# A change to a kernel

A Trainium2 kernel in Tile for eight cores. Each change is traced through the code before it is run; then its result is given, and at the end why.

## The inputs

From the reference program:

~~~python
D_MODEL = 1024
BATCH = 1
SEQ = 512
DEPTH = 1
CHUNK = 64
MEM_LEN = 256
MIX_DIM = D_MODEL
GLA_HEADS = 4
GLA_DV = MIX_DIM // 2 // GLA_HEADS
GLA_DK = GLA_DV // 2
GLA_GATE_RANK = 16
GLA_TAU = 16.0
SB_HEADS = 8
SB_HD = MIX_DIM // 2 // SB_HEADS
SB_BLOCK = 128
MEM_HEADS = 4
MEM_HD = D_MODEL // MEM_HEADS
N_EXPERTS = 32
TOP_K = 4
D_EXPERT = D_MODEL
SWIGLU_LIMIT = 7.0
SWIGLU_ALPHA = 1.702
EXPERT_BLOCK = 128
EPS = 1e-5
Q_G = GLA_HEADS * GLA_DK
V_G = GLA_HEADS * GLA_DV
SB_W = SB_HEADS * SB_HD
IN_SPLITS = (Q_G, Q_G, V_G, GLA_GATE_RANK, V_G, SB_W, SB_W, SB_W)
IN_DIM = sum(IN_SPLITS)
IN_OFFSETS = tuple(int(v) for v in np.cumsum(IN_SPLITS)[:-1])
kernel_name = "hybrid_gla_stickbreak_moe_block"
_drawn_inputs = setup_float32
def setup_float32(seed: int = 0) -> dict:
    key = jax.random.key(0)
    ks = jax.random.split(key, 24)
    def nrm(k, shape, scale):
        return jax.random.normal(k, shape, jnp.float32) * scale
    def gain(k, shape):
        return 1.0 + 0.05 * jax.random.normal(k, shape, jnp.float32)
    L = DEPTH
    return {
        'x': nrm(ks[0], (BATCH, SEQ, D_MODEL), 1.0),
        'mem': nrm(ks[1], (BATCH, MEM_LEN, D_MODEL), 1.0),
        'g_mix': gain(ks[2], (L, D_MODEL)),
        'w_in': nrm(ks[3], (L, D_MODEL, IN_DIM), D_MODEL ** -0.5),
        'w_gla_gate': nrm(ks[4], (L, GLA_GATE_RANK, Q_G), GLA_GATE_RANK ** -0.5),
        'b_gla_gate': nrm(ks[5], (L, Q_G), 0.5),
        'g_gla_head': gain(ks[6], (L, GLA_DV)),
        'w_out': nrm(ks[7], (L, MIX_DIM, D_MODEL), MIX_DIM ** -0.5),
        'g_mem_q': gain(ks[8], (L, D_MODEL)),
        'g_mem_kv': gain(ks[9], (L, D_MODEL)),
        'w_mq': nrm(ks[10], (L, D_MODEL, MEM_HEADS * MEM_HD), D_MODEL ** -0.5),
        'w_mk': nrm(ks[11], (L, D_MODEL, MEM_HEADS * MEM_HD), D_MODEL ** -0.5),
        'w_mv': nrm(ks[12], (L, D_MODEL, MEM_HEADS * MEM_HD), D_MODEL ** -0.5),
        'w_mo': nrm(ks[13], (L, MEM_HEADS * MEM_HD, D_MODEL), (MEM_HEADS * MEM_HD) ** -0.5),
        'g_ffn': gain(ks[14], (L, D_MODEL)),
        'w_router': nrm(ks[15], (L, D_MODEL, N_EXPERTS), D_MODEL ** -0.5),
        'b_router': nrm(ks[16], (L, N_EXPERTS), 0.01),
        'w_gu': nrm(ks[17], (L, N_EXPERTS, D_MODEL, 2 * D_EXPERT), D_MODEL ** -0.5),
        'b_gu': nrm(ks[18], (L, N_EXPERTS, 2 * D_EXPERT), 0.02),
        'w_down': nrm(ks[19], (L, N_EXPERTS, D_EXPERT, D_MODEL), D_EXPERT ** -0.5),
        'b_down': nrm(ks[20], (L, N_EXPERTS, D_MODEL), 0.02),
        'g_final': gain(ks[21], (D_MODEL,)),
    }
def setup_float32(seed=0):
    import zlib
    import numpy as np
    out = dict(_drawn_inputs(seed))
    spreads = {}
    factors = {'b_gu': 5.846, 'b_down': 6.682}
    for name, (base, spread) in spreads.items():
        noise = np.random.default_rng([zlib.crc32(name.encode()), seed]).standard_normal(out[name].shape)
        drawn = base * np.exp(spread * noise) if base else spread * noise
        out[name] = __import__('jax').numpy.asarray(drawn.astype(out[name].dtype))
    for name, factor in factors.items():
        out[name] = (out[name] * factor).astype(out[name].dtype)
    return out
def setup_inputs():
    return {k: jnp.asarray(v).astype(jnp.bfloat16) for k, v in setup_float32(0).items()}
~~~

## The kernel

This version passes the check below. Lines that stand in the diff are not repeated here, as marked.

~~~python
import concourse.bass as bass
import concourse.tile as tile
from concourse import mybir
ACT = mybir.ActivationFunctionType
OP = mybir.AluOpType
AX = mybir.AxisListType
BF = mybir.dt.bfloat16
F32 = mybir.dt.float32
I32 = mybir.dt.int32
GROUPS = [list(range(8))]
CAP = 96
EPS = 1e-5
STAGE = None
# ... lines 14 to 19 stand in the diff
        "b_gu": (None, c, None),
        "w_down": (None, c, None, None),
    }
def kernel(tc, ins, outs):
    nc = tc.nc
    out = outs[0]
# ... lines 26 to 32 stand in the diff
    const = st.enter_context(tc.tile_pool(name="const", bufs=1, side="left"))
    wexp = st.enter_context(tc.tile_pool(name="wexp", bufs=1, side="left"))
    psum = st.enter_context(tc.tile_pool(name="psum", bufs=8, space=bass.MemoryType.PSUM))
    def ps(shape=None, dt=F32):
        t = psum.tile([128, 512] if dt == F32 else [128, 1024], dt, tag="b", name="b")
        return t
    ident = const.tile([128, 128], BF, name="ident")
    G.memset(ident[:], 0.0)
    G.affine_select(out=ident[:], in_=ident[:], pattern=[[-1, 128]], compare_op=OP.not_equal, fill=1.0, base=0, channel_multiplier=1)
    trin = const.tile([128, 128], BF, name="trin")
    G.memset(trin[:], -1.0)
    G.affine_select(out=trin[:], in_=trin[:], pattern=[[-1, 128]], compare_op=OP.is_ge, fill=0.0, base=0, channel_multiplier=1)
    negm = const.tile([128, 128], BF, name="negm")
    G.memset(negm[:], 0.0)
    G.affine_select(out=negm[:], in_=negm[:], pattern=[[1, 128]], compare_op=OP.is_gt, fill=-1e30, base=0, channel_multiplier=-1)
    gt = const.tile([128, 128], BF, name="gt")
    G.memset(gt[:], -1.0 / 16)
    G.affine_select(out=gt[:], in_=gt[:], pattern=[[-1, 128]], compare_op=OP.is_gt, fill=0.0, base=0, channel_multiplier=1)
    G.memset(gt[64:128, 0:64], 0.0)
    ustr = const.tile([128, 128], BF, name="ustr")
    G.memset(ustr[:], 1.0)
    G.affine_select(out=ustr[:], in_=ustr[:], pattern=[[1, 128]], compare_op=OP.is_gt, fill=0.0, base=0, channel_multiplier=-1)
    nones = const.tile([128, 128], BF, name="nones")
    V.memset(nones[:], -1.0)
    ones = const.tile([128, 128], BF, name="ones")
    V.memset(ones[:], 1.0)
    ind = const.tile([128, 2], BF, name="ind")
    V.memset(ind[:], 0.0)
    V.memset(ind[0:64, 0:1], -1.0 / 16)
    V.memset(ind[64:128, 1:2], -1.0 / 16)
    fold = const.tile([128, 128], F32, name="fold")
    G.memset(fold[:], 0.0)
    for b in (0, 64, -64):
        G.affine_select(out=fold[:], in_=fold[:], pattern=[[-1, 128]], compare_op=OP.not_equal, fill=1.0, base=b, channel_multiplier=1)
    selb = const.tile([128, 16], F32, name="selb")
    V.tensor_reduce(out=selb[:], in_=ident[:].rearrange("q (r p) -> q p r", r=8), axis=AX.X, op=OP.add)
    sel = const.tile([128, 4, 64], BF, name="sel")
    V.memset(sel[:], 0.0)
    for j in range(4):
        V.tensor_copy(sel[:, j, j * 16:(j + 1) * 16], selb[:])
    ioti = const.tile([128, CAP], I32, name="ioti")
    G.iota(ioti[:], pattern=[[1, CAP]], base=0, channel_multiplier=0)
    iota = const.tile([128, CAP], BF, name="iota")
    V.tensor_copy(iota[:], ioti[:])
    mhalf = const.tile([128, 1], F32, name="mhalf")
# ... lines 78 to 86 stand in the diff
    bdn = const.tile([32, 1024], BF, name="bdn")
    dense = ExitStack()
    dp = dense.enter_context(tc.tile_pool(name="dense", bufs=1, side="left"))
    mid = ExitStack()
    bp = mid.enter_context(tc.tile_pool(name="mid", bufs=1, side="right"))
    def dtile(shape, dt, name, tag=None):
        return dp.tile(shape, dt, name=name, tag=tag or name)
# ... lines 94 to 253 stand in the diff
    for c in range(4):
        mm(pd[0:64, 256 + 2 * c:258 + 2 * c], spg[:, c, :], ind[:])
    fdec = dtile([128, 256], F32, "fdec")
    S.activation(out=fdec[:], in_=pd[:, 0:256], func=ACT.Exp)
# ... lines 258 to 291 stand in the diff
    sq = dtile([128, 512], BF, "sq")
# ... lines 293 to 312 stand in the diff
        mm(pk[:, 0:256], wmk[:, k, :], mT[:, k, :], k == 0, k == 7)
    for mt in range(2):
        for k in range(8):
            mm(pk[:, 256 + mt * 128:384 + mt * 128], mT[:, k, mt * 128:(mt + 1) * 128], wmv[:, k, :], k == 0, k == 7)
    S.copy(out=kv[:], in_=pk[:])
    kvR = btile([128, 8, 512], BF, "kvR")
    with tc.collective(replica_groups=GROUPS, shared_outs=[kvR[:]], sems=1) as cc:
        (rs,) = cc.sems
        inc = cc.remote_dma_broadcast_einops(kvR[:], kv[:], remote_sem=rs, repeat="R p f -> S p R f")
        cc.wait_inc(rs, inc, acquire=[kvR[:]])
# ... lines 323 to 336 stand in the diff
        ss = bp.tile([128, 1], F32, tag="ss", name="ss", bufs=4)
        S.activation(out=junk[:], in_=xt[:], func=ACT.Square, accum_out=ss[:])
        pf = ps()
        mm(pf[:, 0:1], fold[:], ss[:])
        r = const.tile([128, 1], F32, name=nm)
        V.tensor_scalar(out=r[:], in0=pf[:, 0:1], scalar1=1.0 / 1024, scalar2=EPS, op0=OP.mult, op1=OP.add)
        G.tensor_tensor(out=r[:], in0=r[:], in1=mhalf[:], op=OP.pow)
        return r
    def transp(src, nm):
        p = ps(dt=BF)
        for c in range(4):
            T.transpose(p[:, c * 128:(c + 1) * 128], src[:, c * 128:(c + 1) * 128], ident[:])
# ... lines 349 to 355 stand in the diff
    h2 = btile([128, 512], BF, "h2")
    V.scalar_tensor_tensor(out=h2[:], in0=x2[:], scalar=r2[:], in1=gmq[:], op0=OP.mult, op1=OP.mult)
    h2T = transp(h2, "h2T")
    pq = ps()
    for jt in range(8):
        for k in range(8):
            mm(pq[:, jt * 64:(jt + 1) * 64], wmq[:, k, jt * 128:(jt + 1) * 128], h2T[:, k % 4, k // 4, :], k == 0, k == 7)
    qmT = btile([128, 8, 64], BF, "qmT")
    S.activation(out=qmT[:], in_=pq[:].rearrange("p (j t) -> p j t", j=8), func=ACT.Copy, scale=1.0 / 16)
    pS = ps()
    for i in range(2):
        for kk in range(2):
            for hp in range(2):
                jt = 2 * (hp * 2 + i) + kk
                mm(pS[hp * 64:(hp + 1) * 64, i * 256:(i + 1) * 256], qmT[:, jt, :], kvR[:, jt, 0:256], kk == 0, kk == 1, skip=True)
    nmx = btile([128, 2], F32, "nmx")
    V.tensor_reduce(out=nmx[:], in_=pS[:].rearrange("p (i m) -> p i m", i=2), axis=AX.X, op=OP.max, negate=True)
    pe = btile([128, 2, 256], BF, "pe")
    ls = btile([128, 2], F32, "ls")
    for i in range(2):
        S.activation(out=pe[:, i, :], in_=pS[:, i * 256:(i + 1) * 256], func=ACT.Exp, bias=nmx[:, i:i + 1], accum_out=ls[:, i:i + 1])
    V.reciprocal(out=ls[:], in_=ls[:])
    pn = btile([128, 2, 256], BF, "pn")
    for i in range(2):
        V.tensor_scalar(out=pn[:, i, :], in0=pe[:, i, :], scalar1=ls[:, i:i + 1], scalar2=None, op0=OP.mult)
    pp = ps(dt=BF)
    for i in range(2):
        for mt in range(2):
            o_ = (i * 2 + mt) * 128
            T.transpose(pp[:, o_:o_ + 128], pn[:, i, mt * 128:(mt + 1) * 128], ident[:])
    pT = btile([128, 4, 128], BF, "pT")
    S.copy(out=pT[:], in_=pp[:, 0:512].rearrange("p (a t) -> p a t", a=4))
    pv = ps()
    for jt in range(8):
        hd_ = jt // 2
        hp, i = hd_ // 2, hd_ % 2
        for mt in range(2):
# ... lines 393 to 399 stand in the diff
        d = btile([128, 512], BF, "dump")
        V.tensor_copy(d[:], x3[:])
        evac_dump(d[:], 0, 128, 512)
        d2 = btile([128, 512], BF, "dump2")
        V.tensor_copy(d2[:], x2[:])
        evac_dump(d2[:], 128, 128, 512)
        late.close()
        mid.close()
        st.close()
        return
    r3 = rstd_of(x3, "r3")
    h3f = btile([128, 512], F32, "h3f")
    V.scalar_tensor_tensor(out=h3f[:], in0=x3[:], scalar=r3[:], in1=gff[:], op0=OP.mult, op1=OP.mult)
    h3 = btile([128, 512], BF, "h3")
    S.copy(out=h3[:], in_=h3f[:])
    with tc.collective(replica_groups=GROUPS, shared_outs=[hall[:]], sems=1) as cc:
        (rs,) = cc.sems
        inc = cc.remote_dma_broadcast_einops(hall[:], h3[:], remote_sem=rs, repeat="R (a p) f -> S (R p) a f", sizes={"a": 8})
        cc.wait_inc(rs, inc, acquire=[hall[:]])
    h3l = btile([128, 512], BF, "h3l")
    V.tensor_tensor(out=h3l[:], in0=h3f[:], in1=h3[:], op=OP.subtract)
    hTh = transp(h3, "hTh")
    hTl = transp(h3l, "hTl")
    pl = ps()
    for k in range(8):
        mm(pl[0:64, 0:32], hTh[:, k % 4, k // 4, :], wr[:, k, :], k == 0, False)
    for k in range(8):
        mm(pl[0:64, 0:32], hTl[:, k % 4, k // 4, :], wr[:, k, :], False, False)
    mm(pl[0:64, 0:32], ones[0:1, 0:64], br[:], False, True)
    lg = btile([64, 32], F32, "lg")
    V.tensor_copy(lg[:], pl[0:64, 0:32])
    top = btile([64, 8], F32, "top")
    V.max(out=top[:], in_=lg[:])
    nt = btile([64, 1], F32, "nt")
    V.tensor_scalar(out=nt[:], in0=top[:, 0:1], scalar1=-1.0, scalar2=None, op0=OP.mult)
    eg = btile([64, 32], F32, "eg")
    S.activation(out=eg[:], in_=lg[:], func=ACT.Exp, bias=nt[:])
    em = btile([64, 32], F32, "em")
    gs = btile([64, 1], F32, "gs")
    V.scalar_tensor_tensor(out=em[:], in0=lg[:], scalar=top[:, 3:4], in1=eg[:], op0=OP.is_ge, op1=OP.mult, accum_out=gs[:])
    V.reciprocal(out=gs[:], in_=gs[:])
    gates = btile([64, 32], F32, "gates")
    V.tensor_scalar(out=gates[:], in0=em[:], scalar1=gs[:], scalar2=None, op0=OP.mult)
    with tc.collective(replica_groups=GROUPS, shared_outs=[gall[:]], sems=1) as cc:
        (rs,) = cc.sems
        inc = cc.remote_dma_broadcast_einops(gall[:], gates[:], remote_sem=rs, rearrange="R (j p) (S e) -> S (R p) j e", sizes={"j": 4, "e": 4})
        cc.wait_inc(rs, inc, acquire=[gall[:]])
    gb = btile([64, 32], BF, "gb")
    V.tensor_copy(gb[:], gates[:])
    pgt = ps(dt=BF)
    T.transpose(pgt[0:32, 0:64], gb[:], ident[0:64, 0:64])
    gbT = btile([32, 64], BF, "gbT")
    V.tensor_copy(gbT[:], pgt[0:32, 0:64])
    pbd = ps()
    for h in range(2):
        mm(pbd[h * 64:(h + 1) * 64, :], gbT[:], bdn[:, h * 512:(h + 1) * 512], True, True, skip=True)
    V.tensor_tensor(out=x3b[:], in0=pbd[:], in1=x3[:], op=OP.add)
    mid.close()
    lp = late.enter_context(tc.tile_pool(name="late2", bufs=1, side="right", reuse_waits="tile"))
    gu_w[2] = lp.tile([128, 8, 2048], BF, name="gu2")
    dn_w[2] = lp.tile([128, 8, 1024], BF, name="dn2")
    load_expert(2, gu_w[2], dn_w[2])
    S.preload_act_table_set("exp_and_others")
    msk = lp1.tile([128, 4, 4], BF, name="msk")
    V.tensor_scalar(out=msk[:], in0=gall[:], scalar1=0.0, scalar2=None, op0=OP.is_gt)
    thou = lp1.tile([1, 16], BF, name="thou")
    V.memset(thou[:], 1024.0)
    pp_ = ps()
    pos = pp_[:, 0:16].rearrange("p (j e) -> p j e", j=4)
    mm(pp_[:, 0:16], ones[0:1, :], thou[:], True, True)
    mm(pp_[:, 0:16], ustr[:], msk[:].rearrange("p j e -> p (j e)"), False, True, skip=True)
    for j in range(3):
        for j2 in range(j + 1, 4):
            mm(pos[:, j2, :], ones[:], msk[:, j, :], False, True, skip=True)
    posm = lp1.tile([128, 4, 4], F32, name="posm")
    V.scalar_tensor_tensor(out=posm[:], in0=msk[:], scalar=-1024.0, in1=pos, op0=OP.mult, op1=OP.add)
    P = lp.tile([128, 4, 4, CAP], BF, name="P")
    Pw = lp.tile([128, 4, 4, CAP], BF, name="Pw")
# ... lines 478 to 486 stand in the diff
            dn_w[3] = wexp.tile([128, 8, 1024], BF, tag="dn", name="dn")
            load_expert(3, gu_w[3], dn_w[3])
        gu, dn = gu_w[e], dn_w[e]
        hT = lp1.tile([128, 8, CAP], BF, tag="hT", name="hT", bufs=2)
        for q in range(2):
            pH = ps()
            for c in range(4):
                for j in range(4):
                    mm(pH[:, c * CAP:(c + 1) * CAP], hall[:, q * 4 + j, c * 128:(c + 1) * 128], P[:, e, j, :], j == 0, j == 3)
            S.copy(out=hT[:, q * 4:(q + 1) * 4, :], in_=pH[:, 0:4 * CAP].rearrange("p (c s) -> p c s", c=4))
        for j in range(4):
            V.tensor_scalar(out=Pw[:, e, j, :], in0=iota[:], scalar1=posm[:, j, e:e + 1], scalar2=gall[:, j, e:e + 1], op0=OP.is_equal, op1=OP.mult)
        actT = lp1.tile([128, 8, CAP], BF, tag="actT", name="actT", bufs=2)
        for q in range(2):
            gc = lp1.tile([128, 4, CAP], F32, tag="gc", name="gc", bufs=1)
            lc = lp1.tile([128, 4, CAP], F32, tag="lc", name="lc", bufs=1)
            for part_ in range(2):
                pG = ps()
                for c in range(4):
                    ft = part_ * 8 + q * 4 + c
                    for k in range(8):
                        mm(pG[:, c * CAP:(c + 1) * CAP], gu[:, k, ft * 128:(ft + 1) * 128], hT[:, k, :], k == 0, k == 7)
                for c in range(4):
                    ft = part_ * 8 + q * 4 + c
                    b = (bgT if part_ == 0 else bgl)[:, e * 16 + ft:e * 16 + ft + 1]
                    V.tensor_scalar(out=(gc if part_ == 0 else lc)[:, c, :], in0=pG[:, c * CAP:(c + 1) * CAP], scalar1=b, scalar2=7.0 + part_, op0=OP.add, op1=OP.min)
            tn = lp1.tile([128, 4, CAP], F32, tag="tn", name="tn", bufs=1)
            S.activation(out=tn[:], in_=gc[:], func=ACT.Tanh, scale=0.851)
            V.scalar_tensor_tensor(out=lc[:], in0=lc[:], scalar=-6.0, in1=gc[:], op0=OP.max, op1=OP.mult)
            V.tensor_scalar(out=tn[:], in0=tn[:], scalar1=1.0, scalar2=0.5, op0=OP.add, op1=OP.mult)
            V.tensor_tensor(out=actT[:, q * 4:(q + 1) * 4, :], in0=tn[:], in1=lc[:], op=OP.mult)
        for h in range(2):
            pY = ps()
            for f in range(8):
                mm(pY[0:CAP, :], actT[:, f, :], dn[:, f, h * 512:(h + 1) * 512], f == 0, f == 7)
            S.copy(out=y[:, e, h * 512:(h + 1) * 512], in_=pY[0:CAP, :])
        pPT = ps(dt=BF)
        for j in range(4):
            T.transpose(pPT[0:CAP, j * 128:(j + 1) * 128], Pw[:, e, j, :], ident[:])
        S.copy(out=PT[:, e, :], in_=pPT[0:CAP, 0:512])
    for j in range(4):
        for h in range(2):
            pc = ps()
            for e in range(4):
                mm(pc[:], PT[:, e, j * 128:(j + 1) * 128], y[:, e, h * 512:(h + 1) * 512], e == 0, e == 3)
            if h == 0:
# ... lines 533 to 539 stand in the diff
            inc = cc.remote_dma_broadcast_einops(recv[:, j, :], part[:, j, :], remote_sem=cc.sems[j], rearrange="R (S p) f -> S (R p) f")
        for j in range(4):
            cc.wait_inc(cc.sems[j], inc, acquire=[recv[:, j, :]])
    pR = ps()
    for j in range(4):
        for h in range(2):
            mm(pR[h * 64:(h + 1) * 64, :], sel[:, j, :], recv[:, j, h * 512:(h + 1) * 512], j == 0, j == 3, skip=True)
    x4 = lp.tile([128, 512], F32, name="x4")
    V.tensor_tensor(out=x4[:], in0=pR[:], in1=x3b[:], op=OP.add)
    jk = lp.tile([128, 512], BF, name="jk")
    ss4 = lp.tile([128, 1], F32, name="ss4")
    S.activation(out=jk[:], in_=x4[:], func=ACT.Square, accum_out=ss4[:])
    pf = ps()
    mm(pf[:, 0:1], fold[:], ss4[:])
    r4 = lp.tile([128, 1], F32, name="r4")
    V.tensor_scalar(out=r4[:], in0=pf[:, 0:1], scalar1=1.0 / 1024, scalar2=EPS, op0=OP.mult, op1=OP.add)
# ... lines 556 to 562 stand in the diff
        cc.wait_inc(rs, inc, acquire=[fin[:]])
    ov = out[0].rearrange("(r t) (h f) -> h t r f", t=64, h=2)
    nc.sync.dma_start(out=ov[0], in_=fin[0:64, :, :])
    nc.scalar.dma_start(out=ov[1], in_=fin[64:128, :, :])
    late.close()
    st.close()
~~~

## The check

Each version is built for the chip and then run in the instruction-level simulator with its race detector on. The run must end, and the outputs must be finite and agree with the reference within bounds. A version can fail by a data race, a semaphore race, a deadlock, NaN or inf, wrong values, a read of memory that it has not written, or a refusal by the build. The simulator fills memory that was never written with NaN and refuses most reads of bytes that still belong to an earlier tile. Tile gives a tile its slot at its first write; tiles of one tag take their slots in the order in which the code first writes them, while other ready work may be reordered; a deadlock over slots is found when the kernel is built.

## Change 1, to the kernel above

~~~diff
--- before.py
+++ after.py
@@ -14,6 +14,7 @@
 def input_shard_spec():
     c = ("core_a", "core_b", "hbm")
     return {
+        "w_in": (None, c, None),
         "w_mk": (None, None, c),
         "w_mv": (None, None, c),
         "w_gu": (None, c, None, None),
@@ -26,7 +27,6 @@
     V, S, G, T = nc.vector, nc.scalar, nc.gpsimd, nc.tensor
     def mm(o, l, r, start=True, stop=True, skip=False):
         return T.matmul(o, l, r, start=start, stop=stop, skip_group_check=skip)
-    pid = nc.sync.partition_id()
     from contextlib import ExitStack
     st = ExitStack()
     st.enter_context(tc.manual_schedule(engines={mybir.EngineType.Activation}))
@@ -78,9 +78,7 @@
     V.memset(mhalf[:], -0.5)
     epst = const.tile([128, 1], F32, name="epst")
     V.memset(epst[:], EPS)
-    x3b = const.tile([128, 512], F32, name="x3b")
     gfin = const.tile([128, 512], BF, name="gfin")
-    hall = const.tile([128, 8, 512], BF, tag="hall", name="hall")
     gall = const.tile([128, 4, 4], F32, name="gall")
     bgT = const.tile([128, 64], F32, name="bgT")
     bgl = const.tile([128, 64], F32, name="bgl")
@@ -94,160 +92,189 @@
     def btile(shape, dt, name, tag=None):
         return bp.tile(shape, dt, name=name, tag=tag or name)
     X = ins["x"][0]
-    W = ins["w_in"][0]
-    x_sb = dtile([128, 4, 1024], BF, "x_sb", "x8")
-    gmix = dtile([128, 1024], BF, "gmix", "gmix")
-    S.dma_start(out=gmix[:], in_=ins["g_mix"][0].partition_broadcast(128))
+    oc = None
+    bulk = []
+    def load(o, i):
+        d = nc.sync.dma_start(out=o, in_=i)
+        if len(bulk) >= 4:
+            tc.add_manual_dep(d.ins, bulk[-4].ins.name, mybir.DependencyInfo(mybir.DependencyClass.Sync, mybir.DependencyReason.DATA), reason="bulk")
+        bulk.append(d)
+        return d
+    ident_f = dtile([128, 128], F32, "ident_f")
+    V.tensor_copy(ident_f[:], ident[:])
+    st1 = btile([128, 8192], BF, "st1", "wmq")
+    st2 = btile([128, 8192], BF, "st2", "wout")
+    w_raw = st1[:, 0:3088]
+    x_sb = st1[:, 4096:8192].rearrange("p (c d) -> p c d", c=4)
+    stA = st2[:, 0:2048].rearrange("p (s c) -> p s c", s=8)
+    stB = st2[:, 2048:4608].rearrange("p (s c) -> p s c", s=8)
+    g8 = dtile([8, 128], BF, "g8")
+    wgate = dtile([16, 256], BF, "wgate")
+    nc.sync.dma_start(out=w_raw[:, 1552:3088], in_=ins["w_in"][0][:, 1552:3088])
+    S.dma_start(out=w_raw[:, 0:1552], in_=ins["w_in"][0][:, 0:1552])
     for c in range(4):
         nc.sync.dma_start(out=x_sb[:, c, :], in_=X[c * 128:(c + 1) * 128, :])
-    wA = dtile([128, 8, 128], BF, "wA")
-    wB = dtile([128, 8, 128], BF, "wB")
-    wC = dtile([128, 8, 320], BF, "wC")
-    wglr = dtile([128, 8, 16], BF, "wglr")
-    wgate = dtile([16, 64], BF, "wgate")
-    bgate = dtile([1, 64], BF, "bgate")
-    hd = (pid // 2) * 64
+    S.dma_start(out=g8[:], in_=ins["g_mix"][0].rearrange("(k p) -> k p", p=128))
+    S.dma_start(out=wgate[:], in_=ins["w_gla_gate"][0])
+    S.preload_act_table_set("softplus")
+    pid = nc.sync.partition_id()
     oc = pid * 64
-    other = (pid + 1 - (pid % 2) * 2) * 64
-    def wcols(base, n=64):
-        return W[:, bass.ds(base, n)].rearrange("(k p) c -> p k c", p=128)
-    S.dma_start(out=wglr[:], in_=W[:, 1024:1040].rearrange("(k p) c -> p k c", p=128))
-    nc.sync.dma_start(out=wA[:, :, 0:64], in_=wcols(oc + 1552))
-    nc.sync.dma_start(out=wA[:, :, 64:128], in_=wcols(oc + 2064))
-    nc.sync.dma_start(out=wgate[:], in_=ins["w_gla_gate"][0][:, bass.ds(hd, 64)])
-    nc.sync.dma_start(out=bgate[:], in_=ins["b_gla_gate"][0:1, bass.ds(hd, 64)])
-    nc.sync.dma_start(out=wC[:, :, 0:64], in_=wcols(oc + 2576))
-    nc.sync.dma_start(out=wC[:, :, 64:128], in_=wcols(hd + 256))
-    nc.sync.dma_start(out=wC[:, :, 128:192], in_=wcols(oc + 512))
-    nc.sync.dma_start(out=wC[:, :, 192:256], in_=wcols(other + 512))
-    nc.sync.dma_start(out=wB[:, :, 0:64], in_=wcols(oc + 1040))
-    nc.sync.dma_start(out=wB[:, :, 64:128], in_=wcols(hd))
+    bgate = dtile([128, 64], BF, "bgate")
+    nc.sync.dma_start(out=bgate[:], in_=ins["b_gla_gate"][0][bass.ds((pid // 2) * 64, 64)].partition_broadcast(128))
     ghead = dtile([64, 1], BF, "ghead")
     nc.sync.dma_start(out=ghead[:], in_=ins["g_gla_head"][0][bass.ds((pid % 2) * 64, 64)].unsqueeze(1))
-    mem_sb = dtile([128, 2, 1024], BF, "mem_sb", "m4")
+    mem_sb = dtile([128, 2, 1024], BF, "mem_sb")
     gkv = dtile([128, 1024], BF, "gkv")
-    S.dma_start(out=mem_sb[:], in_=ins["mem"][0].rearrange("(c p) d -> p c d", p=128))
-    S.dma_start(out=gkv[:], in_=ins["g_mem_kv"][0].partition_broadcast(128))
+    load(mem_sb[:], ins["mem"][0].rearrange("(c p) d -> p c d", p=128))
+    load(gkv[:], ins["g_mem_kv"][0].partition_broadcast(128))
     wmk = dtile([128, 8, 128], BF, "wmk")
     wmv = dtile([128, 8, 128], BF, "wmv")
-    nc.sync.dma_start(out=wmk[:], in_=ins["w_mk"][0].rearrange("(k p) c -> p k c", p=128))
-    nc.sync.dma_start(out=wmv[:], in_=ins["w_mv"][0].rearrange("(k p) c -> p k c", p=128))
-    wout = btile([128, 8, 1024], BF, "wout")
-    wo = ins["w_out"][0]
-    nc.sync.dma_start(out=wout[0:64, :, :], in_=wo[0:512, :].rearrange("(r p) n -> p r n", p=64))
-    nc.sync.dma_start(out=wout[64:128, :, :], in_=wo[512:1024, :].rearrange("(r p) n -> p r n", p=64))
+    load(wmk[:], ins["w_mk"][0].rearrange("(p k) c -> p k c", k=8))
+    load(wmv[:], ins["w_mv"][0].rearrange("(p k) c -> p k c", k=8))
     xres = btile([128, 512], BF, "xres")
     for h in range(2):
         nc.sync.dma_start(out=xres[h * 64:(h + 1) * 64, :], in_=X[bass.ds(oc, 64), h * 512:(h + 1) * 512])
     gmq = btile([128, 512], BF, "gmq")
     gff = btile([128, 512], BF, "gff")
-    for t_, nm in ((gmq, "g_mem_q"), (gff, "g_ffn")):
+    for t_, gs_ in ((gmq, ins["g_mem_q"][0]), (gff, ins["g_ffn"][0]), (gfin, ins["g_final"])):
         for h in range(2):
-            nc.sync.dma_start(out=t_[h * 64:(h + 1) * 64, :], in_=ins[nm][0][h * 512:(h + 1) * 512].partition_broadcast(64))
-    for h in range(2):
-        nc.sync.dma_start(out=gfin[h * 64:(h + 1) * 64, :], in_=ins["g_final"][h * 512:(h + 1) * 512].partition_broadcast(64))
-    wmq = btile([128, 8, 1024], BF, "wmq")
-    nc.sync.dma_start(out=wmq[:], in_=ins["w_mq"][0].rearrange("(k p) n -> p k n", p=128))
-    wmo = btile([128, 8, 1024], BF, "wmo")
-    nc.sync.dma_start(out=wmo[:], in_=ins["w_mo"][0].rearrange("(k p) n -> p k n", p=128))
+            load(t_[h * 64:(h + 1) * 64, :], gs_[h * 512:(h + 1) * 512].partition_broadcast(64))
     wr = btile([128, 8, 32], BF, "wr")
-    nc.sync.dma_start(out=wr[:], in_=ins["w_router"][0].rearrange("(k p) e -> p k e", p=128))
+    load(wr[:], ins["w_router"][0].rearrange("(k p) e -> p k e", p=128))
     br = btile([1, 32], BF, "br")
-    nc.sync.dma_start(out=br[:], in_=ins["b_router"][0:1, :])
+    load(br[:], ins["b_router"][0:1, :])
     bgu_r = dtile([64, 128], BF, "bgu_r")
-    nc.sync.dma_start(out=bgu_r[:], in_=ins["b_gu"][0].rearrange("e (f p) -> (e f) p", p=128))
-    nc.sync.dma_start(out=bdn[:], in_=ins["b_down"][0])
-    def load_expert(e, gu_t, dn_t):
-        for q in range(4):
-            nc.sync.dma_start(out=gu_t[:, 2 * q:2 * q + 2, :], in_=ins["w_gu"][0, e][q * 256:(q + 1) * 256, :].rearrange("(k p) n -> p k n", p=128))
-        for q in range(2):
-            nc.sync.dma_start(out=dn_t[:, 4 * q:4 * q + 4, :], in_=ins["w_down"][0, e][q * 512:(q + 1) * 512, :].rearrange("(k p) n -> p k n", p=128))
-    gu_w, dn_w = {}, {}
-    gu_w[0] = wexp.tile([128, 8, 2048], BF, tag="gu", name="gu")
-    dn_w[0] = wexp.tile([128, 8, 1024], BF, tag="dn", name="dn")
-    load_expert(0, gu_w[0], dn_w[0])
+    load(bgu_r[:], ins["b_gu"][0].rearrange("e (f p) -> (e f) p", p=128))
+    load(bdn[:], ins["b_down"][0])
     def evac_dump(ap, p0, rows, cols):
         nc.sync.dma_start(out=out[0, p0:p0 + rows, 0:cols], in_=ap)
     def close():
         dense.close()
         mid.close()
         st.close()
-    xnT = dtile([128, 8, 512], BF, "xnT")
+    pg = ps(dt=BF)
+    T.transpose(pg[0:16, 0:128], w_raw[:, 1024:1040], ident[:])
+    wglT = dtile([16, 128], BF, "wglT")
+    V.tensor_copy(wglT[:], pg[0:16, 0:128])
+    pw = ps()
+    mm(pw[:, 0:256], wglT[:], wgate[:])
+    V.tensor_copy(stA[:, :, 0:192].rearrange("p s (a c) -> p a s c", a=3), w_raw[:, 1552:3088].rearrange("p (a s c) -> p a s c", a=3, s=8))
+    for d in range(2):
+        V.tensor_copy(stA[:, d::2, 192:256], w_raw[:, 256:512].rearrange("p (s c) -> p s c", s=4))
+    S.copy(out=stB[:, :, 0:64], in_=w_raw[:, 512:1024].rearrange("p (s c) -> p s c", s=8))
+    vgx = w_raw[:, 512:1024].rearrange("p (s d c) -> p s d c", d=2, c=64)
+    for d in range(2):
+        V.tensor_copy(stB[:, d::2, 64:128], vgx[:, :, 1 - d, :])
+        S.copy(out=stB[:, d::2, 256:320], in_=w_raw[:, 0:256].rearrange("p (s c) -> p s c", s=4))
+        V.tensor_copy(stB[:, d::2, 128:192], pw[:, 0:256].rearrange("p (s c) -> p s c", s=4))
+    S.copy(out=stB[:, :, 192:256], in_=w_raw[:, 1040:1552].rearrange("p (s c) -> p s c", s=8))
+    wA = dtile([128, 8, 256], BF, "wA")
+    wB = dtile([128, 8, 320], BF, "wB")
+    with tc.collective(replica_groups=GROUPS, shared_outs=[wA[:], wB[:]], sems=2) as cc:
+        inc = cc.remote_dma_broadcast_einops(wA[:], stA, remote_sem=cc.sems[0], rearrange="R p S c -> S p R c")
+        inc2 = cc.remote_dma_broadcast_einops(wB[:], stB, remote_sem=cc.sems[1], rearrange="R p S c -> S p R c")
+        cc.wait_inc(cc.sems[0], inc, acquire=[wA[:]])
+        cc.wait_inc(cc.sems[1], inc2, acquire=[wB[:]])
+    pgm = ps(dt=BF)
+    T.transpose(pgm[:, 0:8], g8[:], ident[0:8, 0:8])
+    gm = dtile([128, 8], F32, "gm")
+    V.tensor_copy(gm[:], pgm[:, 0:8])
+    gm1 = dtile([128, 8], F32, "gm1")
+    V.tensor_scalar(out=gm1[:], in0=pgm[:, 0:8], scalar1=-1.0, scalar2=None, op0=OP.add)
+    xT = dtile([128, 8, 512], BF, "xT")
+    ss = dtile([128, 4], F32, "ssx")
+    rx = dtile([128, 4], F32, "rx")
+    prb = ps()
     for c in range(4):
-        junk = dp.tile([128, 1024], BF, tag="junk", name="junk", bufs=1)
-        ss = dp.tile([128, 1], F32, tag="ss", name="ss", bufs=4)
-        S.activation(out=junk[:], in_=x_sb[:, c, :], func=ACT.Square, accum_out=ss[:])
-        r = dp.tile([128, 1], F32, tag="r", name="r", bufs=4)
-        V.tensor_scalar(out=r[:], in0=ss[:], scalar1=1.0 / 1024, scalar2=EPS, op0=OP.mult, op1=OP.add)
-        G.tensor_tensor(out=r[:], in0=r[:], in1=mhalf[:], op=OP.pow)
-        xn = dp.tile([128, 1024], BF, tag="xn", name="xn", bufs=2)
-        V.scalar_tensor_tensor(out=xn[:], in0=x_sb[:, c, :], scalar=r[:], in1=gmix[:], op0=OP.mult, op1=OP.mult)
         pt = ps(dt=BF)
         for k in range(8):
-            T.transpose(pt[:, k * 128:(k + 1) * 128], xn[:, k * 128:(k + 1) * 128], ident[:])
-        S.copy(out=xnT[:, :, c * 128:(c + 1) * 128], in_=pt[:].rearrange("p (k t) -> p k t", k=8))
-    mT = dtile([128, 8, 256], BF, "mT")
-    for c in range(2):
+            T.transpose(pt[:, k * 128:(k + 1) * 128], x_sb[:, c, k * 128:(k + 1) * 128], ident[:])
+        S.copy(out=xT[:, :, c * 128:(c + 1) * 128], in_=pt[:].rearrange("p (k t) -> p k t", k=8))
         junk = dp.tile([128, 1024], BF, tag="junk", name="junk", bufs=1)
-        ss = dp.tile([128, 1], F32, tag="ss", name="ss", bufs=4)
-        S.activation(out=junk[:], in_=mem_sb[:, c, :], func=ACT.Square, accum_out=ss[:])
-        r = dp.tile([128, 1], F32, tag="r", name="r", bufs=4)
-        V.tensor_scalar(out=r[:], in0=ss[:], scalar1=1.0 / 1024, scalar2=EPS, op0=OP.mult, op1=OP.add)
-        G.tensor_tensor(out=r[:], in0=r[:], in1=mhalf[:], op=OP.pow)
-        xn = dp.tile([128, 1024], BF, tag="xn", name="xn", bufs=2)
-        V.scalar_tensor_tensor(out=xn[:], in0=mem_sb[:, c, :], scalar=r[:], in1=gkv[:], op0=OP.mult, op1=OP.mult)
-        pt = ps(dt=BF)
-        for k in range(8):
-            T.transpose(pt[:, k * 128:(k + 1) * 128], xn[:, k * 128:(k + 1) * 128], ident[:])
-        S.copy(out=mT[:, :, c * 128:(c + 1) * 128], in_=pt[:].rearrange("p (k t) -> p k t", k=8))
-    pg = ps(dt=BF)
+        S.activation(out=junk[:], in_=x_sb[:, c, :], func=ACT.Square, accum_out=ss[:, c:c + 1])
+    xg = dtile([128, 8, 512], BF, "xg", "xg")
+    xd = dtile([128, 8, 512], BF, "xd", "xd")
     for k in range(8):
-        T.transpose(pg[0:16, k * 128:(k + 1) * 128], wglr[:, k, :], ident[:])
-    wglT = dtile([16, 1024], BF, "wglT")
-    V.tensor_copy(wglT[:], pg[0:16, :])
-    pw = ps()
+        V.tensor_scalar(out=xg[:, k, :], in0=xT[:, k, :], scalar1=gm[:, k:k + 1], scalar2=None, op0=OP.mult)
+    V.tensor_scalar(out=rx[:], in0=ss[:], scalar1=1.0 / 1024, scalar2=EPS, op0=OP.mult, op1=OP.add)
+    G.tensor_tensor(out=rx[:], in0=rx[:], in1=mhalf[:].to_broadcast([128, 4]), op=OP.pow)
     for k in range(8):
-        mm(pw[:, k * 64:(k + 1) * 64], wglT[:, k * 128:(k + 1) * 128], wgate[:])
-    V.tensor_copy(wC[:, :, 256:320], pw[:].rearrange("p (k c) -> p k c", k=8))
+        V.tensor_scalar(out=xd[:, k, :], in0=xT[:, k, :], scalar1=gm1[:, k:k + 1], scalar2=None, op0=OP.mult)
+    for c in range(4):
+        mm(prb[:, c * 128:(c + 1) * 128], rx[:, c:c + 1].to_broadcast([128, 128]), ident_f[:])
+    rbc = dtile([128, 512], F32, "rbc")
+    S.copy(out=rbc[:], in_=prb[:])
     gh2 = dtile([64, 1], F32, "gh2")
     V.tensor_scalar(out=gh2[:], in0=ghead[:], scalar1=1.0, scalar2=None, op0=OP.mult)
-    pb = ps(dt=BF)
-    T.transpose(pb[:, 0:64], bgu_r[:], ident[0:64, 0:64])
-    V.tensor_copy(bgT[:], pb[:, 0:64])
-    V.tensor_scalar(out=bgl[:], in0=pb[:, 0:64], scalar1=1.0, scalar2=None, op0=OP.add)
+    wout = btile([128, 8, 1024], BF, "wout", "wout")
+    wo = ins["w_out"][0]
+    for q in range(2):
+        for h in range(2):
+            load(wout[h * 64:(h + 1) * 64, 4 * q:4 * q + 4, :], wo[h * 512 + q * 256:h * 512 + (q + 1) * 256, :].rearrange("(r p) n -> p r n", p=64))
+    wmq = btile([128, 8, 1024], BF, "wmq", "wmq")
+    def load_rows(t_, src):
+        for q in range(4):
+            load(t_[:, 2 * q:2 * q + 2, :], src[q * 256:(q + 1) * 256, :].rearrange("(k p) n -> p k n", p=128))
+    load_rows(wmq, ins["w_mq"][0])
+    def load_expert(e, gu_t, dn_t):
+        for q in range(8):
+            load(gu_t[:, q, :], ins["w_gu"][0, e][q * 128:(q + 1) * 128, :])
+        load_rows(dn_t, ins["w_down"][0, e])
+    gu_w, dn_w = {}, {}
+    gu_w[0] = wexp.tile([128, 8, 2048], BF, tag="gu", name="gu")
+    dn_w[0] = wexp.tile([128, 8, 1024], BF, tag="dn", name="dn")
+    load_expert(0, gu_w[0], dn_w[0])
     pA = ps()
     for k in range(8):
-        mm(pA[:], wA[:, k, :], xnT[:, k, :], k == 0, k == 7)
+        mm(pA[:], wA[:, k, 0:128], xg[:, k, :], k == 0, k == 7)
     qsT = dtile([64, 512], BF, "qsT")
     ksT = dtile([64, 512], BF, "ksT")
-    S.activation(out=qsT[:], in_=pA[0:64, :], func=ACT.Copy, scale=0.125)
-    V.tensor_copy(ksT[:], pA[64:128, :])
-    vkv = dtile([128, 4, 256], BF, "vkv")
-    spg = dtile([128, 4, 64], BF, "spg")
-    for c in range(4):
+    V.scalar_tensor_tensor(out=qsT[:], in0=pA[0:64, :], scalar=0.125, in1=rbc[0:64, :], op0=OP.mult, op1=OP.mult)
+    V.tensor_tensor(out=ksT[:], in0=pA[64:128, :], in1=rbc[64:128, :], op=OP.mult)
+    vv = dtile([128, 4, 192], BF, "vv")
+    kgf = dtile([128, 4, 64], F32, "kgf")
+    glg = dtile([128, 4, 64], F32, "glg")
+    def proj_c(c):
         pC = ps()
+        first = True
+        for xx in (xT, xd):
+            for k in range(8):
+                l = xx[:, k, c * 128:(c + 1) * 128]
+                mm(pC[:, 0:128], l, wA[:, k, 128:256], first, True, skip=not first)
+                first = False
+                mm(pC[:, 128:256], l, wB[:, k, 0:128], False, True, skip=True)
         for k in range(8):
-            mm(pC[:, 0:320], xnT[:, k, c * 128:(c + 1) * 128], wC[:, k, :], k == 0, k == 7)
-        mm(pC[:, 256:320], ones[0:1, :], bgate[:], False, True, skip=True)
-        S.activation(out=spg[:, c, :], in_=pC[:, 256:320], func=ACT.Softplus, scale=-1.0)
-        V.tensor_copy(vkv[:, c, :], pC[:, 0:256])
+            mm(pC[:, 256:320], xg[:, k, c * 128:(c + 1) * 128], wB[:, k, 128:192], False, True, skip=True)
+        V.scalar_tensor_tensor(out=glg[:, c, :], in0=pC[:, 256:320], scalar=rx[:, c:c + 1], in1=bgate[:], op0=OP.mult, op1=OP.add)
+        V.tensor_scalar(out=kgf[:, c, :], in0=pC[:, 64:128], scalar1=rx[:, c:c + 1], scalar2=None, op0=OP.mult)
+        V.tensor_scalar(out=vv[:, c, 64:192], in0=pC[:, 128:256], scalar1=rx[:, c:c + 1], scalar2=None, op0=OP.mult)
+        V.tensor_scalar(out=vv[:, c, 0:64], in0=pC[:, 0:64], scalar1=rx[:, c:c + 1], scalar2=None, op0=OP.mult)
+    proj_c(0)
     zt = []
-    spAT = dtile([128, 2, 4, 512], BF, "spAT", "x8")
-    sp = spAT[:, 0]
+    sph = dtile([128, 2, 4, 512], BF, "sph")
     for i in range(4):
         z = ps()
         zt.append(z)
         mm(z[:, i * 128:512], ksT[:, i * 128:(i + 1) * 128], qsT[:, i * 128:512], True, True)
         mm(z[:, i * 128:(i + 1) * 128], ident[:], negm[:], False, True, skip=True)
-        S.activation(out=sp[:, i, i * 128:512], in_=z[:, i * 128:512], func=ACT.Softplus)
+        spf = dp.tile([128, 512], F32, tag="spf", name="spf", bufs=2)
+        S.activation(out=spf[:, i * 128:512], in_=z[:, i * 128:512], func=ACT.Softplus)
+        V.tensor_copy(sph[:, 0, i, i * 128:512], spf[:, i * 128:512])
+        V.tensor_tensor(out=sph[:, 1, i, i * 128:512], in0=spf[:, i * 128:512], in1=sph[:, 0, i, i * 128:512], op=OP.subtract)
+    for c in range(1, 4):
+        proj_c(c)
+    spg = dtile([128, 4, 64], BF, "spg")
+    S.activation(out=spg[:], in_=glg[:], func=ACT.Softplus, scale=-1.0)
     pB = ps()
-    for k in range(8):
-        mm(pB[:], wB[:, k, :], xnT[:, k, :], k == 0, k == 7)
+    for xx in (xT, xd):
+        for k in range(8):
+            mm(pB[:], wB[:, k, 192:320], xx[:, k, :], k == 0 and xx is xT, k == 7 and xx is xd)
+    rgs = dtile([64, 512], F32, "rgs")
+    V.tensor_tensor(out=rgs[:], in0=pB[0:64, :], in1=rbc[0:64, :], op=OP.mult)
     qgT = dtile([64, 512], BF, "qgT")
-    V.tensor_scalar(out=qgT[:], in0=pB[64:128, :], scalar1=0.125, scalar2=None, op0=OP.mult)
-    for i in range(3, -1, -1):
-        for j in range(i, 4):
-            mm(zt[i][:, j * 128:512], trin[:] if j == i else nones[:], sp[:, j, j * 128:512], False, True, skip=True)
+    V.scalar_tensor_tensor(out=qgT[:], in0=pB[64:128, :], scalar=0.125, in1=rbc[64:128, :], op0=OP.mult, op1=OP.mult)
+    spr = dtile([64, 512], F32, "spr")
+    S.activation(out=spr[:], in_=rgs[:], func=ACT.Softplus, scale=-1.0)
     S.preload_act_table_set("natural_log_exp_and_others")
     pd = ps()
     mm(pd[:, 0:256], gt[:], spg[:].rearrange("p c d -> p (c d)"))
@@ -258,34 +285,31 @@
     dec = dtile([64, 8], F32, "dec")
     S.activation(out=dec[:], in_=pd[0:64, 256:264], func=ACT.Exp)
     kdec = dtile([128, 4, 64], BF, "kdec")
-    V.tensor_tensor(out=kdec[:], in0=vkv[:, :, 64:128], in1=fdec[:].rearrange("p (c d) -> p c d", c=4), op=OP.mult)
-    AT = spAT[:, 1]
-    for i in range(4):
+    V.tensor_tensor(out=kdec[:], in0=kgf[:], in1=fdec[:].rearrange("p (c d) -> p c d", c=4), op=OP.mult)
+    for i in range(3, -1, -1):
+        for j in range(i, 4):
+            for hl in range(2):
+                mm(zt[i][:, j * 128:512], trin[:] if j == i else nones[:], sph[:, hl, j, j * 128:512], False, True, skip=True)
+    AT = dtile([128, 4, 512], BF, "AT", "xg")
+    for i in (3, 2, 1, 0):
         S.activation(out=AT[:, i, i * 128:512], in_=zt[i][:, i * 128:512], func=ACT.Exp)
-    oT = dtile([128, 512], BF, "oT")
-    po = ps()
-    for i in range(4):
-        mm(po[64:128, i * 128:512], vkv[:, i, 0:64], AT[:, i, i * 128:512], i == 0, True, skip=True)
-    V.tensor_copy(oT[64:128, :], po[64:128, :])
-    th = dp.tile([64, 512], F32, name="th", tag="xn", bufs=2)
-    S.activation(out=th[:], in_=pB[0:64, :], func=ACT.Exp, scale=-1.0)
-    V.tensor_scalar(out=th[:], in0=th[:], scalar1=1.0, scalar2=None, op0=OP.add)
-    V.reciprocal(out=th[:], in_=th[:])
-    sg = dp.tile([64, 512], F32, name="sg", tag="xn", bufs=2)
-    V.tensor_tensor(out=sg[:], in0=th[:], in1=pB[0:64, :], op=OP.mult)
+    oh = dtile([128, 8, 2, 64], BF, "oh")
     pU = [ps(), ps()]
     for n in range(8):
         c, b = n // 2, (n % 2) * 64
-        mm(pU[n % 2][0:64, c * 128:(c + 1) * 128], kdec[b:b + 64, c, :], vkv[b:b + 64, c, 128:256])
-    stf = dtile([64, 8, 128], F32, "stf", "m4")
-    stb = dtile([64, 8, 128], BF, "stb", "junk")
+        mm(pU[n % 2][0:64, c * 128:(c + 1) * 128], kdec[b:b + 64, c, :], vv[b:b + 64, c, 64:192])
+    stf = dtile([64, 8, 128], F32, "stf", "wA")
+    stb = dtile([64, 8, 128], BF, "stb")
     for n in range(8):
         u = pU[n % 2][0:64, (n // 2) * 128:(n // 2 + 1) * 128]
         if n == 0:
             V.tensor_copy(stf[:, 0, :], u)
         else:
             V.scalar_tensor_tensor(out=stf[:, n, :], in0=stf[:, n - 1, :], scalar=dec[:, n:n + 1], in1=u, op0=OP.mult, op1=OP.add)
-        G.tensor_copy(out=stb[:, n, :], in_=stf[:, n, :])
+        S.copy(out=stb[:, n, :], in_=stf[:, n, :])
+    po = ps()
+    for n_, i in enumerate((0, 3, 2, 1)):
+        mm(po[64:128, i * 128:512], vv[:, i, 0:64], AT[:, i, i * 128:512], n_ == 0, True, skip=True)
     pog = ps()
     for n in range(8):
         mm(pog[:, n * 64:(n + 1) * 64], stb[:, n, :], qgT[:, n * 64:(n + 1) * 64])
@@ -293,20 +317,46 @@
     S.activation(out=sq[:], in_=pog[:], func=ACT.Square)
     pss = ps()
     mm(pss[0:64, :], ones[:, 0:64], sq[:])
-    rg = dtile([64, 512], F32, "rg", "gmix")
+    V.tensor_tensor(out=rgs[:], in0=pog[0:64, :], in1=rgs[:], op=OP.mult)
+    rg = dp.tile([64, 512], F32, tag="spf", name="rg", bufs=2)
     S.activation(out=rg[:], in_=pss[0:64, :], func=ACT.Ln, scale=1.0 / 128, bias=epst[0:64, :])
-    S.activation(out=rg[:], in_=rg[:], func=ACT.Exp, scale=-0.5)
-    V.tensor_tensor(out=rg[:], in0=rg[:], in1=pog[0:64, :], op=OP.mult)
-    V.scalar_tensor_tensor(out=oT[0:64, :], in0=rg[:], scalar=gh2[:], in1=sg[:], op0=OP.mult, op1=OP.mult)
+    V.scalar_tensor_tensor(out=rg[:], in0=rg[:], scalar=0.5, in1=spr[:], op0=OP.mult, op1=OP.add)
+    S.activation(out=rg[:], in_=rg[:], func=ACT.Exp, scale=-1.0)
+    of = dtile([128, 512], F32, "of")
+    S.copy(out=of[64:128, :], in_=po[64:128, :])
+    V.scalar_tensor_tensor(out=of[0:64, :], in0=rgs[:], scalar=gh2[:], in1=rg[:], op0=OP.mult, op1=OP.mult)
+    ofv = of[:].rearrange("p (s t) -> p s t", s=8)
+    V.tensor_copy(oh[:, :, 0, :], ofv)
+    V.tensor_tensor(out=oh[:, :, 1, :], in0=ofv, in1=oh[:, :, 0, :], op=OP.subtract)
     if STAGE == "oT":
-        evac_dump(oT[:], 0, 128, 512)
+        od = dtile([128, 512], BF, "od")
+        V.tensor_copy(od[:], of[:])
+        evac_dump(od[:], 0, 128, 512)
         close()
         return
-    oR = btile([128, 8, 64], BF, "oR")
+    oR = btile([128, 8, 128], BF, "oR")
     with tc.collective(replica_groups=GROUPS, shared_outs=[oR[:]], sems=1) as cc:
         (rs,) = cc.sems
-        inc = cc.remote_dma_broadcast_einops(oR[:], oT[:].rearrange("p (s t) -> p s t", s=8), remote_sem=rs, rearrange="R p S t -> S p R t")
+        inc = cc.remote_dma_broadcast_einops(oR[:], oh[:].rearrange("p s a t -> p s (a t)"), remote_sem=rs, rearrange="R p S t -> S p R t")
         cc.wait_inc(rs, inc, acquire=[oR[:]])
+    mT = dtile([128, 8, 256], BF, "mT", "xd")
+    for c in range(2):
+        junk = dp.tile([128, 1024], BF, tag="junk", name="junk", bufs=1)
+        ss = dp.tile([128, 1], F32, tag="ss", name="ss", bufs=2)
+        S.activation(out=junk[:], in_=mem_sb[:, c, :], func=ACT.Square, accum_out=ss[:])
+        r = dp.tile([128, 1], F32, tag="r", name="r", bufs=2)
+        V.tensor_scalar(out=r[:], in0=ss[:], scalar1=1.0 / 1024, scalar2=EPS, op0=OP.mult, op1=OP.add)
+        G.tensor_tensor(out=r[:], in0=r[:], in1=mhalf[:], op=OP.pow)
+        xn = dp.tile([128, 1024], BF, tag="xn", name="xn", bufs=2)
+        V.scalar_tensor_tensor(out=xn[:], in0=mem_sb[:, c, :], scalar=r[:], in1=gkv[:], op0=OP.mult, op1=OP.mult)
+        pt = ps(dt=BF)
+        for k in range(8):
+            T.transpose(pt[:, k * 128:(k + 1) * 128], xn[:, k::8], ident[:])
+        S.copy(out=mT[:, :, c * 128:(c + 1) * 128], in_=pt[:].rearrange("p (k t) -> p k t", k=8))
+    pb = ps(dt=BF)
+    T.transpose(pb[:, 0:64], bgu_r[:], ident[0:64, 0:64])
+    V.tensor_copy(bgT[:], pb[:, 0:64])
+    V.tensor_scalar(out=bgl[:], in0=pb[:, 0:64], scalar1=1.0, scalar2=None, op0=OP.add)
     kv = dtile([128, 512], BF, "kv")
     pk = ps()
     for k in range(8):
@@ -323,14 +373,18 @@
     dense.close()
     late = ExitStack()
     lp1 = late.enter_context(tc.tile_pool(name="late1", bufs=1, side="left", reuse_waits="tile"))
+    wmo = lp1.tile([128, 8, 1024], BF, tag="wmo", name="wmo")
+    load_rows(wmo, ins["w_mo"][0])
+    hall = lp1.tile([128, 8, 512], BF, tag="hall", name="hall")
+    x3b = lp1.tile([128, 512], F32, name="x3b")
     gu_w[1] = lp1.tile([128, 8, 2048], BF, name="gu1")
     dn_w[1] = lp1.tile([128, 8, 1024], BF, name="dn1")
     load_expert(1, gu_w[1], dn_w[1])
-    def colproj(lhs, w):
+    def colproj(lhss, w):
         p = ps()
-        for r_ in range(8):
+        for n_, (r_, l) in enumerate(lhss):
             for h in range(2):
-                mm(p[h * 64:(h + 1) * 64, :], lhs(r_), w[:, r_, h * 512:(h + 1) * 512], r_ == 0, r_ == 7, skip=True)
+                mm(p[h * 64:(h + 1) * 64, :], l, w[:, r_, h * 512:(h + 1) * 512], n_ == 0, n_ == len(lhss) - 1, skip=True)
         return p
     def rstd_of(xt, nm):
         junk = bp.tile([128, 512], BF, tag="jk5", name="jk5", bufs=2)
@@ -349,7 +403,7 @@
         t = btile([128, 4, 2, 64], BF, nm)
         S.copy(out=t[:], in_=p[:, 0:512].rearrange("p (c h t) -> p c h t", c=4, h=2))
         return t
-    pX = colproj(lambda r_: oR[:, r_, :], wout)
+    pX = colproj([(r_, oR[:, r_, a_ * 64:(a_ + 1) * 64]) for a_ in range(2) for r_ in range(8)], wout)
     x2 = btile([128, 512], F32, "x2")
     V.tensor_tensor(out=x2[:], in0=pX[:], in1=xres[:], op=OP.add)
     r2 = rstd_of(x2, "r2")
@@ -393,7 +447,7 @@
             mm(pv[:, jt * 64:(jt + 1) * 64], kvR[:, jt, 256 + mt * 128:384 + mt * 128], pT[:, i * 2 + mt, hp * 64:(hp + 1) * 64], mt == 0, mt == 1)
     omT = btile([128, 8, 64], BF, "omT")
     S.copy(out=omT[:], in_=pv[:].rearrange("p (j t) -> p j t", j=8))
-    pO = colproj(lambda r_: omT[:, r_, :], wmo)
+    pO = colproj([(r_, omT[:, r_, :]) for r_ in range(8)], wmo)
     x3 = btile([128, 512], F32, "x3")
     V.tensor_tensor(out=x3[:], in0=pO[:], in1=x2[:], op=OP.add)
     if STAGE == "x3":
@@ -478,9 +532,10 @@
     for e in range(4):
         for j in range(4):
             V.tensor_scalar(out=P[:, e, j, :], in0=iota[:], scalar1=posm[:, j, e:e + 1], scalar2=None, op0=OP.is_equal)
-    y = lp.tile([CAP, 4, 1024], BF, name="y")
+    yp = lp1.tile([128, 2, 4, 1024], BF, tag="wmo", name="yp")
+    y = yp[0:CAP, 0]
+    part = yp[:, 1]
     PT = lp.tile([CAP, 4, 512], BF, name="PT")
-    part = lp.tile([128, 4, 1024], BF, tag="pf", name="part")
     for e in range(4):
         if e == 3:
             gu_w[3] = wexp.tile([128, 8, 2048], BF, tag="gu", name="gu")
@@ -533,7 +588,7 @@
                 S.copy(out=part[:, j, 0:512], in_=pc[:])
             else:
                 V.tensor_copy(part[:, j, 512:1024], pc[:])
-    recv_t = const.tile([128, 8, 512], BF, tag="hall", name="recv")
+    recv_t = lp1.tile([128, 8, 512], BF, tag="hall", name="recv")
     recv = recv_t[:].rearrange("p (j h) f -> p j (h f)", j=4)
     with tc.collective(replica_groups=GROUPS, shared_outs=[recv_t[:]], sems=4) as cc:
         for j in range(4):
@@ -556,7 +611,7 @@
     G.tensor_tensor(out=r4[:], in0=r4[:], in1=mhalf[:], op=OP.pow)
     yo = lp.tile([128, 512], BF, name="yo")
     V.scalar_tensor_tensor(out=yo[:], in0=x4[:], scalar=r4[:], in1=gfin[:], op0=OP.mult, op1=OP.mult)
-    fin = lp.tile([128, 8, 512], BF, tag="pf", name="fin")
+    fin = lp1.tile([128, 8, 512], BF, tag="wmo", name="fin")
     with tc.collective(replica_groups=GROUPS, shared_outs=[fin[:]], sems=1) as cc:
         (rs,) = cc.sems
         inc = cc.remote_dma_broadcast_einops(fin[:], yo[:], remote_sem=rs, repeat="R p f -> S p R f")
~~~

### Trace

1. Hunks in order, no judgement.
 - `w_in` is sharded on rows, so each core holds [128, 3088]; `pid` moves down.
 - `x3b` and `hall` leave `const`.
 - Loading: `load` with a dependence four loads back; `st1` (tag "wmq") and `st2` (tag "wout") are staging; a new two-semaphore collective fills `wA`, `wB`.
 - Projections: `xT`, `xg`, `xd`, `rbc`, `proj_c`, split softplus `sph`.
 - Tail of attention: `AT` on tag "xg", `stf` on "wA", `rg` on "spf"; `oh` holds two parts; `oR` is doubled; `mT` on "xd".
 - `wmo`, `hall`, `x3b` go to `late1`; `colproj` takes a list; `yp`, `fin` share tag "wmo"; `recv` shares "hall".

2. Does it fit? Per-partition bytes, small tiles rounded to 32.
 - `const`: seven 256-byte masks 1792, `ind` 32, `fold` 512, `selb` 64, `sel` 512, `ioti` 384, `iota` 192, `mhalf`/`epst` 64, `gfin` 1024, `gall` 64, `bgT`/`bgl` 512, `bdn` 2048, `r2`/`r3` 64: 7264. `wexp`: 49152.
 - `dense`: `ident_f` to `ghead` 1440, `mem_sb` 4096, `gkv` 2048, `wmk`/`wmv` 4096, `bgu_r`/`wglT` 512, `wA` 4096, `wB` 5120, `xT`/`xg`/`xd` 24576, `junk` 2048, `rbc` 2048, `qsT`/`ksT` 2048, `vv` 1536, `kgf`/`glg` 2048, `sph` 8192, `spf` 4096, `spg` 512, `rgs` 2048, `qgT` 1024, `spr` 2048, `fdec` 1024, `kdec` 512, `oh`/`stb`/`of` 6144, `sq` 1024, `xn` 4096, `kv` 1024, small columns about 300: near 87700.
 - `mid`: 32768 for the two big tags, `oR` 2048, `kvR` 8192, the rest near 24100: near 67100.
 - The sum is near 211200. The Trainium skill's SBUF page gives about 208 KiB usable, 212992. The margin is about 1.7 KiB, thin but positive.
 - After `dense.close()`, `late1` holds `wmo` 16384, `hall` 8192, `x3b` 2048, expert 1 49152 and about 10900 more: 86700, less than `dense`.

3. Are all staged columns written, with the right weights?
 - In `stA`, slot s: a=0,1,2 place columns 1552+64s, 2064+64s, 2576+64s at 0:192; `stA[:, d::2, 192:256]` takes 256+64·(s//2). For s=5, d=1, that is head 2, as `hd + 256` was.
 - `stB` 0:64 is 512+64s; 64:128 uses `1 - d`, the old `other`; 128:192 is the gate; 192:256 is 1040+64s; 256:320 is head s//2 from 0:256. All 320 columns have a writer.
 - The gate: `wglT` [16,128] and `wgate` [16,256] give `pw` [128,256], this core's rows of the product.
 - `wA[:, R, :]` holds core R's rows, and `xT[:, k, :]` holds features 128k onward. These match if shard R is core R's block; the gate scatter `(S e)` with the same axes `c` orders experts the same way. Columns 3088:4096 of `st1` have no reader. It closes.

4. Reuse of `st1`/`st2`: can the `wmq` or `wout` load land early, or wait in a ring? `wmq` is written after the transposes and squares of `x_sb` and the copies out of `w_raw`; none needs `wmq`. `wout` waits on the two sends reading `stA`/`stB`; those need no later sync load. Small loads such as `bgate` precede the big ones in the code. The four-back edge points at an earlier load on the same queue, so if `d` waits on the named instruction it is acyclic. The argument names `from_inst, to_inst.name` do not state the direction, but an object given a name to wait on is the natural form. Left as a small doubt.

5. PSUM flags in `pC`. Does `mm(pC[:, 128:256], ..., False, True)` add onto stale data? The first matmul is `first`=True on columns 0:128, all 128 partitions. The Trainium skill's PSUM page says `first_mm` clears the bits of the whole 2 KiB bank over the written quadrants, so 128:256 and 256:320 find clear bits, overwrite, then accumulate. Trip k=0 of `xd` adds at 0:128 and 128:256. No other start occurs in the bank. Closed. `pB` starts at k=0 of `xT` only and ends at k=7 of `xd`.

6. PSUM slots and the fixed ACT order. Eight banks: `z0..z3` hold four until the `AT` exps. `pC` 1 to 3 and `pB` take the rest; `pC` frees through VectorE reads, with no ACT instruction needed. `spg` waits for `glg`, `spr` for `rgs`; both producers come from matmuls ahead. `pd` takes a freed bank, then the exps free `z`. `prb` is created before the `pt` tiles but first written after them, which the slot rule allows. `rbc` needs `rx`, which needs the four squares ahead of it on ACT. No cycle.

7. Tag reuse. `AT` (4096 B) replaces `xg` after the last gate matmul of `proj_c(3)`. `mT` replaces `xd` after `pB`. `stf` (4096 B) replaces `wA` after `proj_c(3)`; peers' writes to `wA` were collected by `cc.wait_inc(cc.sems[0], ...)` before its first read. `rg` is the fifth tile on "spf" with two slots; tiles one to four are read by VectorE only. `y` and `part` are disjoint halves of `yp`, 16384 B, after `wmo`'s last use in `pO`. `fin` waits for the sends of `part`.

8. Arithmetic.
 - `xT` + `xd` with `gm` and `gm - 1` is x·g; `rx` multiplies afterwards per token: as `scalar1=rx[:, c:c+1]` where tokens are partitions, as `rbc` where they are columns. `prb[m, n]` sums `rx[k]·ident_f[k, n]`, which is `rx[n]`. Correct.
 - `glg` = gate·rx + `bgate`, then softplus(-·), as before.
 - `rg` = exp(-(0.5·ln + softplus(-r))) = rstd·sigmoid(r); `rgs` = `pog`·r. The product with `gh2` equals the old form. The overwrite of `rgs` follows the softplus read, a tracked dependence.
 - `sph` parts both multiply `trin`/`nones`, so they sum to the fp32 softplus. `z` gets one start each; the later adds find bits set.
 - `xn[:, k::8]` column p is feature 8p+k; `"(p k) c -> p k c"` loads row 8p+k at [p, k]. They match.
 - `oh[:, s, a, t]` flattens to a·64+t; `colproj` reads `a_ * 64`. All 16 pairs use `w[:, r_]`. Correct.

9. Operand legality. `ksT` reads `pA[64:128]` in PSUM and `rbc[64:128]` in SBUF: one PSUM input. `rgs` with `pog` likewise. `of[0:64]` takes `rgs`, `rg` and `gh2` all from partition 0. GpSimd touches `rx` and `mhalf` only, in SBUF. `po` starts at i=0, whose range 0:512 covers the later ones on partitions 64:128; the order 0, 3, 2, 1 keeps it first. The fp32 matmul with a step-0 stationary operand is not forbidden by the printed rules; the Trainium skill does not say more. A "softplus" table name is likewise an unseen name of the builder.

10. Remote writes. `wA` and `wB` have separate semaphores and a wait each, so one send's increments cannot meet the other's wait. They are the first tiles under their tags. `hall`, moved to `late1`, is named in `shared_outs` of its collective, as is `recv_t`, so the collective knows the tile whose earlier users must finish.

11. Weighing. No fault is established. The riskiest new access is the `wout` load over `st2` while sends of `stA`/`stB` may be in flight; the tag "wout" with one slot closes it. The remaining risks are a space margin near 1.7 KiB and the builder's acceptance of the table name and the manual dependence. The forecast is a pass, with a build refusal as the likeliest alternative.

Verdict before the run: it passes the check (chance of passing: 73 in 100).

### Result

The version passed the check.

## Why change 1 passed

A near version deadlocked:

~~~text
concourse.bass_interp.DeadlockException: Deadlock detected!
Tile st2_174 (needed by I-251, InstTensorCopy from kernel.py::182) is waiting for a slot of tag 'wout' of pool 'mid' (bufs=1); all of that tag's slots are held by wout_218.
Tile wmq_223 (needed by I-224, InstDMACopy from kernel.py::98) is waiting for a slot of tag 'wmq' (without tag= or offset=, a tile's tag is its name) of pool 'mid' (bufs=1); all of that tag's slots are held by st1_173.
If the tiles on a line above must be live at the same time, raise bufs= for their tag or give some of them another tag.
[cut]
~~~

From that version to this one:

~~~diff
--- before.py
+++ after.py
@@ -147,22 +147,4 @@
     load(bgu_r[:], ins["b_gu"][0].rearrange("e (f p) -> (e f) p", p=128))
     load(bdn[:], ins["b_down"][0])
-    wout = btile([128, 8, 1024], BF, "wout", "wout")
-    wo = ins["w_out"][0]
-    for q in range(2):
-        for h in range(2):
-            load(wout[h * 64:(h + 1) * 64, 4 * q:4 * q + 4, :], wo[h * 512 + q * 256:h * 512 + (q + 1) * 256, :].rearrange("(r p) n -> p r n", p=64))
-    wmq = btile([128, 8, 1024], BF, "wmq", "wmq")
-    def load_rows(t_, src):
-        for q in range(4):
-            load(t_[:, 2 * q:2 * q + 2, :], src[q * 256:(q + 1) * 256, :].rearrange("(k p) n -> p k n", p=128))
-    load_rows(wmq, ins["w_mq"][0])
-    def load_expert(e, gu_t, dn_t):
-        for q in range(8):
-            load(gu_t[:, q, :], ins["w_gu"][0, e][q * 128:(q + 1) * 128, :])
-        load_rows(dn_t, ins["w_down"][0, e])
-    gu_w, dn_w = {}, {}
-    gu_w[0] = wexp.tile([128, 8, 2048], BF, tag="gu", name="gu")
-    dn_w[0] = wexp.tile([128, 8, 1024], BF, tag="dn", name="dn")
-    load_expert(0, gu_w[0], dn_w[0])
     def evac_dump(ap, p0, rows, cols):
         nc.sync.dma_start(out=out[0, p0:p0 + rows, 0:cols], in_=ap)
@@ -225,4 +207,22 @@
     gh2 = dtile([64, 1], F32, "gh2")
     V.tensor_scalar(out=gh2[:], in0=ghead[:], scalar1=1.0, scalar2=None, op0=OP.mult)
+    wout = btile([128, 8, 1024], BF, "wout", "wout")
+    wo = ins["w_out"][0]
+    for q in range(2):
+        for h in range(2):
+            load(wout[h * 64:(h + 1) * 64, 4 * q:4 * q + 4, :], wo[h * 512 + q * 256:h * 512 + (q + 1) * 256, :].rearrange("(r p) n -> p r n", p=64))
+    wmq = btile([128, 8, 1024], BF, "wmq", "wmq")
+    def load_rows(t_, src):
+        for q in range(4):
+            load(t_[:, 2 * q:2 * q + 2, :], src[q * 256:(q + 1) * 256, :].rearrange("(k p) n -> p k n", p=128))
+    load_rows(wmq, ins["w_mq"][0])
+    def load_expert(e, gu_t, dn_t):
+        for q in range(8):
+            load(gu_t[:, q, :], ins["w_gu"][0, e][q * 128:(q + 1) * 128, :])
+        load_rows(dn_t, ins["w_down"][0, e])
+    gu_w, dn_w = {}, {}
+    gu_w[0] = wexp.tile([128, 8, 2048], BF, tag="gu", name="gu")
+    dn_w[0] = wexp.tile([128, 8, 1024], BF, tag="dn", name="dn")
+    load_expert(0, gu_w[0], dn_w[0])
     pA = ps()
     for k in range(8):
~~~

The order of first writes on the one-slot tags "wmq" and "wout" could most easily have broken. `st1` and `wmq` share a slot, as do `st2` and `wout`, and tiles of one tag are first written in code order. Here the `wout` loads and `load_rows(wmq, ins["w_mq"][0])` stand after the copies into `stA`/`stB`, the collective that sends them and the transposes and squares of `x_sb`. So `st2` takes its slot first, and both staging tiles can retire before the loads overwrite them.

In the near version those loads stand before `V.tensor_copy(stA[:, :, 0:192]...`, the first write of `st2`. Since a tile takes its slot at its first write, not at the `btile` call, `wout` took "wout" first. The message says so: `st2_174` waits for the slot held by `wout_218`, and `wmq_223` for the one held by `st1_173`. `st1` cannot retire, because copies into `st2` still have to read `w_raw`. `wout` cannot retire either: its reader `pX` needs `oR`, which descends from `wA`/`wB`, sent from `st2`. The rule is the stated slot rule, and the message shows it; the build stops, so no program reaches a chip.

The trace in hindsight. The forecast was right. Step 4 decided it: no reader of the staging tiles needs the later loads. It says small loads "precede the big ones in the code" but never states that `st2`'s first write precedes the `wout` load, which is the point that decides. One sentence is false. Step 9's "GpSimd touches `rx` and `mhalf` only" leaves out `r` in the loop over `mem_sb`, which `G.tensor_tensor(out=r[:], ...)` raises to a power; `r` is in SBUF too, so the step's conclusion stands. Step 11's "the tag "wout" with one slot closes it" holds for an overwrite during the sends, but it is not enough: the near version has that same one-slot tag and deadlocks, and code order is what prevents that. The pass settles the doubts over the space margin, a cycle through the manual dependence and the "softplus" set name, as far as build and simulator go.

To carry over. When a staging tile shares a one-slot tag with a weight tile, check that the code's first write of the staging tile comes before the weight's load and that none of its reads needs that load; the place of the tile call does not count.
